# A change to a kernel

A Trainium2 kernel in raw Bass. Each change is traced through the code before it is run; then its result is given, and at the end why.

## The inputs

From the reference program:

~~~python
D_MODEL = 1024
BATCH = 1
SEQ = 2048
DEPTH = 1
CHUNK = 64
N_META = 16
N_MIXERS = 3
POOL_WINDOWS = (2, 4, 8, 16)
N_POOL_GROUPS = len(POOL_WINDOWS)
POOL_GROUP = D_MODEL // N_POOL_GROUPS
N_HEADS = 8
HEAD_DIM = D_MODEL // N_HEADS
KV_LATENT = D_MODEL // 4
IDX_HEADS = 8
IDX_DIM = 64
TOPK_MAX = 256
Q_BLOCK = 128
CONV_WIDTH = 3
D_FF = -(-8 * D_MODEL // (3 * 256)) * 256
B_PROJ = D_MODEL + KV_LATENT + IDX_HEADS * IDX_DIM + IDX_DIM + IDX_HEADS
ALPHA = (2.0 * DEPTH) ** 0.25
BETA = (8.0 * DEPTH) ** -0.25
LN_EPS = 1e-5
kernel_name = "hybrid_pool_dsa_shortconv_deepnorm_trunk"
_drawn_inputs = setup_inputs
def setup_inputs(seed: int = 0) -> dict:
    key = jax.random.key(seed)
    ks = iter(jax.random.split(key, 32))
    n_a, n_b, n_c = _n_of_kind(0), _n_of_kind(1), _n_of_kind(2)
    def nrm(shape, scale):
        return jax.random.normal(next(ks), shape, jnp.float32) * scale
    def near_one(shape):
        return 1.0 + nrm(shape, 0.02)
    d = D_MODEL
    return {
        "x": nrm((BATCH, SEQ, d), 1.0),
        "meta": nrm((N_META, d), 1.0),
        "a_w_in": nrm((n_a, d, d), d ** -0.5),
        "a_w_group": nrm((n_a, N_POOL_GROUPS, POOL_GROUP, POOL_GROUP), POOL_GROUP ** -0.5),
        "a_scale": near_one((n_a, d)),
        "a_w_out": nrm((n_a, d, d), BETA * d ** -0.5),
        "b_w_in": nrm((n_b, d, B_PROJ), d ** -0.5),
        "b_w_uk": nrm((n_b, N_HEADS, HEAD_DIM, KV_LATENT), HEAD_DIM ** -0.5),
        "b_w_uv": nrm((n_b, N_HEADS, KV_LATENT, HEAD_DIM), KV_LATENT ** -0.5),
        "b_w_out": nrm((n_b, d, d), BETA * d ** -0.5),
        "c_w_in": nrm((n_c, d, 3 * d), d ** -0.5),
        "c_conv": nrm((n_c, CONV_WIDTH, d), CONV_WIDTH ** -0.5),
        "c_w_out": nrm((n_c, d, d), BETA * d ** -0.5),
        "ln_mix_g": near_one((DEPTH, d)),
        "ln_mix_b": nrm((DEPTH, d), 0.02),
        "ffn_w_gu": nrm((DEPTH, d, 2 * D_FF), d ** -0.5),
        "ffn_w_down": nrm((DEPTH, D_FF, d), BETA * D_FF ** -0.5),
        "ln_ffn_g": near_one((DEPTH, d)),
        "ln_ffn_b": nrm((DEPTH, d), 0.02),
    }
def setup_inputs(seed=0):
    import zlib
    import numpy as np
    out = dict(_drawn_inputs(seed))
    spreads = {}
    factors = {'meta': 8.0, 'a_scale': 6.832, 'ln_mix_b': 2.743, 'ln_ffn_g': 2.882, 'ln_ffn_b': 2.903}
    for name, (base, spread) in spreads.items():
        noise = np.random.default_rng([zlib.crc32(name.encode()), seed]).standard_normal(out[name].shape)
        drawn = base * np.exp(spread * noise) if base else spread * noise
        out[name] = __import__('jax').numpy.asarray(drawn.astype(out[name].dtype))
    for name, factor in factors.items():
        out[name] = (out[name] * factor).astype(out[name].dtype)
    return out
~~~

## The kernel

This version passes the check below. Parts that the changes do not touch are left out, as marked.

~~~python
import functools
import math
from contextlib import ExitStack
import concourse.bass as bass
from concourse import mybir
F32 = mybir.dt.float32
F32R = mybir.dt.float32r
ALU = mybir.AluOpType
ACT = mybir.ActivationFunctionType
P = 128
TOK = 512
CW = 256
# ... lines 13 to 18 left out
H = max(WINDOWS)
KB = 1024
NP = 7
def trunk(nc, x, x_t, meta_t, w_in, first_t, second_t, w_group_t, w_out, mix_g, mix_b, w_gu, w_down, ffn_g, ffn_b,
          out, fold_dram, h_dram, hf_dram, af_dram, wt_dram, a22_dram, ft_dram):
    SEQ, D = x.shape
    N_META = meta_t.shape[2]
    JF = w_gu.shape[0]
    KT = D // P
    BLOCKS = SEQ // TOK
    TT = TOK // P
    PAIRS = D // CW
    HALVES = D // TOK
    KC = KT // 2
    MIXC = KT // KC
    CHUNK = KT * CW
    assert KT == 8 and PAIRS == GROUPS == TT == HALVES * MIXC and N_META == H and CHUNK == KC * TOK == 2 * D
# ... lines 36 to 45 left out
    def c_in(h, i):
        return MIX0 + h * HALF_CHUNKS + i
# ... lines 48 to 59 left out
    Q = 32
    QT = P // Q
    assert QT == 4 and D // QT == KT * Q
# ... lines 63 to 65 left out
    with ExitStack() as ctx:
        def sb(name, shape, dt=F32):
            return ctx.enter_context(nc.sbuf_tensor(name, shape, dt))
        def sem(name):
            return ctx.enter_context(nc.semaphore(name))
# ... lines 71 to 76 left out
        mov = [at(f"mov{n}", R0 + off * KB, [P, KT, 2, TOK], F32R) for n, off in enumerate((32, 0))]
        ring = [[at(f"ring{h}{n}", R0 + off * KB, [P, 2, KC, TOK], F32R) for n, off in enumerate(offs)]
                for h, offs in enumerate(((32, 48), (16, 0)))]
        group_t = at("group_t", R0, [P, GROUPS, 2, TOK], F32R)
        idle = at("idle", R0 + 16 * KB, [P, TOK], F32R)
        first = at("first", R0 + 18 * KB, [P, 3 * KT + 2 * TOK])
        second = at("second", R0 + 24 * KB, [P, 2 * TOK])
        fold_st = at("fold_st", R0 + 64 * KB, [P, GROUPS, 2, D])
        d11, d21, d12, e3, d22 = (at(f"d{n}", R0 + (64 + 8 * n) * KB, [P, KC, TOK]) for n in range(5))
# ... lines 86 to 93 left out
        hist = at("hist", G0 + 5 * KB, [P, KT, H])
        meta_sb = at("meta_sb", G0 + 6 * KB, [P, KT, N_META])
        meta_rows = at("meta_rows", G0 + 7 * KB, [P, CW])
        zm = [at(f"zm{n}", off, [P, TT, D]) for n, off in enumerate((Z0, N0))]
        gb = at("gb", GB0, [P, 2, D])
        meta_s = at("meta_s", N0, [P, KT, P], F32R)[:]
        st_mix = [at(f"st_mix{n}", R0 + off * KB, [P, 4, KC, P]) for n, off in enumerate((80, 88))]
        ss_mix = at("ss_mix", R0 + 96 * KB, [P, 4, KC, P])
        nat_gu = at("nat_gu", N0, [P, 2, QT, D // QT])
        st_gu = at("st_gu", Z0, [P, 4, KC, P])
        ss_gu = at("ss_gu", Z0 + 8 * KB, [P, 4, KC, P])
        FA_AT = (32, 48, 64, 80, 96, 0, 16)
        fa = [[at(f"fa{i}", R0 + FA_AT[i] * KB, [P, 2, TT, KC, P], F32R) for i in range(NP)]]
        fa.append([at("fb0", Z0, [P, 2, TT, KC, P], F32R)])
        fa[1] += [at(f"fb{i}", R0 + FA_AT[i - 1] * KB, [P, 2, TT, KC, P], F32R) for i in range(1, NP)]
        fs = [at(f"fs{n}", off, [P, TT, KC, P]) for n, off in enumerate((N0, V0, G0))]
        wf = at("wf", W0, [P, 8, 2, KC, P], F32R)
        wr = at("wr", X0, [P, 2, 4, KC * P])
        u2 = [at(f"u2{n}", off, [P, TOK]) for n, off in enumerate((X0 + 16 * KB, X0 + 18 * KB, X0 + 20 * KB, G0 + 8 * KB))]
        wt = at("wt", X0 + 16 * KB, [P, 3, KC * P])
# ... lines 114 to 118 left out
        dt_raw = [at(f"dt_raw{e}", off, [P, 4, TOK // 2]) for e, off in enumerate((GB0, V0))]
        dt_t = [at(f"dt_t{e}", off + 4 * KB, [P, 4, TOK // 2]) for e, off in enumerate((GB0, V0))]
# ... lines 121 to 131 left out
        ident = sb("ident", [P, P])
        parts = sb("parts", [P, N_META])
        mix_gb_sb = sb("mix_gb_sb", [P, 2 * KT])
# ... lines 135 to 142 left out
        acc = ctx.enter_context(nc.psum_tensor("acc", [P, 6, TOK], F32))
        turn = ctx.enter_context(nc.psum_tensor("turn", [P, 2, TOK], F32))
# ... lines 145 to 148 left out
        z_landed = [[sem(f"z_landed{e}{j}") for j in range(TT)] for e in range(2)]
# ... lines 150 to 154 left out
        rows_stored = [[sem(f"rows_stored{e}{j}") for j in range(TT)] for e in range(2)]
# ... lines 156 to 159 left out
        pair_landed = [sem("pair_landed0"), sem("pair_landed1")]
        st_stored = [sem("st_stored0"), sem("st_stored1")]
# ... lines 162 to 174 left out
        mix_gb_kept = sem("mix_gb_kept")
# ... lines 176 to 206 left out
        d_lo_ready = sem("d_lo_ready")
# ... lines 208 to 212 left out
        added = sem("added")
# ... lines 214 to 220 left out
        normed = sem("normed")
# ... lines 222 to 227 left out
        turn_done = sem("turn_done")
        turn_taken = sem("turn_taken")
        ss_made = sem("ss_made")
# ... lines 231 to 254 left out
        group_sb = zm[0][:, 0:2, :].rearrange("p a d -> p (a d)")
        scale_sb = first[:, 0:KT]
        mix_g_sb, mix_b_sb = (mix_gb_sb[:, n * KT:(n + 1) * KT] for n in range(2))
        FINE = 2
# ... lines 259 to 271 left out
        def group_raw(n):
            return (first[:, 3 * KT:3 * KT + TOK], second[:, TOK:], group_sb[:, GROUP_PIECE[n]])[n]
        def wout_raw(grp, e, cols):
            if grp == 0 and (e, cols.start) == (0, 0):
                return first[:, 3 * KT + TOK:]
# ... lines 277 to 279 left out
        def x_raw(b, i):
            return zm[0][:, i] if b == 0 and i >= 2 else nat[:, i % 2]
        def raw_of(c, slot):
            return raw_first[:] if c == c_in(0, 0) else raw[:, slot]
        def after_fold(c):
            return c - (GROUPS - 1)
        LAST = BLOCKS - 1
        LAST_HALF = LAST // 2
        MIX_END = c_mix(LAST_HALF, NP - 1) + 1
        def mov_of(b):
            return mov[b in (1, 2)]
# ... lines 291 to 297 left out
        A_BANK = (acc[:, 4, :], acc[:, 5, :], turn[:, 0, :], turn[:, 1, :])
# ... lines 299 to 304 left out
        def added_by(h, t, m):
            return h * HALF_ADDS + ADDED[t] + (2 if t == 3 else 1) * (m + 1)
# ... lines 307 to 311 left out
        def out_is_done(eng, h, t, m):
            if m < TT - 1:
                eng.wait_ge(out_done, (NP * h + t) * (TT - 1) + m + 1)
            else:
                eng.wait_ge(chunk_done, mix_done(h, t))
        def bank(n, which):
            return acc[:, 3 * (n % 2) + which, :]
# ... lines 319 to 331 stand in the diff
        def form_place(q):
            half, i = form_of(q)
            return fa[1][0] if q == NP else fa[half][i]
        FS_SLOT = (1, 2, 1, 2, 1, 2, 1, 0, 1, 0, 1, 0, 1, 0)
        def fs_uses(q):
            return FS_SLOT[:q].count(FS_SLOT[q])
        def fs_holder(q):
# ... lines 339 to 347 left out
        FORM_HI.update({(HALF_UNITS - 1, place): NP + q for place, q in ((1, 2), (3, 3), (5, 4), (6, 5))})
# ... lines 349 to 354 left out
        TF_STEP = [{n: v for v, n in enumerate(units)} for units in TF_UNITS]
# ... lines 356 to 364 left out
        def turned_in(n):
            step, at_ = (n - TURN0) // 3, (n - TURN0) % 3
            return (TT + step, 2 * at_) if n >= TURN0 and step < TT and at_ < 2 else (None, None)
# ... lines 368 to 372 left out
        def down_bank(k):
            return acc[:, k % 8, :] if k % 8 < 6 else turn[:, k % 8 - 6, :]
# ... lines 375 to 379 left out
        def _(sp):
            def load_chunk(c, slot, src):
                if c == c_in(0, 1):
                    sp.wait_ge(wout_lo_ready, wout_before(GROUPS))
                elif c > c_in(0, 1):
                    sp.wait_ge(w_lo_ready, after_fold(c - 2))
                for t in (2, 3, 5, 6):
                    if c == c_mix(0, t):
                        sp.wait_ge(ft_stored, 16 * KC)
                src = src.rearrange("p a b -> p (a b)")
                sp.dma_start(raw_of(c, slot)[:, 0:src.shape[1]], src).then_inc(raw_landed[slot], 16)
# ... lines 391 to 400 left out
            def load_x(b, i):
                if b == 1 and i < 2:
                    sp.wait_ge(x_lo_ready, i + 1)
                elif b:
# ... lines 405 to 408 left out
            def load_z(b, j):
                e = b % 2
                if b >= 2:
                    sp.wait_ge(rows_stored[e][j], 16)
                    sp.wait_ge(turn_done, TT * (j + 1))
                elif not e:
# ... lines 415 to 418 left out
                sp.dma_start(zm[e][:, j, :], x_rows[:, b * TT + j, :]).then_inc(z_landed[e][j], 16)
            def store_h(b, j):
                sp.wait_ge(normed, b * TT + (LAST_ROWS.index(j) if b == LAST else j) + 1)
                sp.dma_start(h_rows[:, b * TT + j, :], zm[b % 2][:, j, :]).then_inc(rows_stored[b % 2][j], 16)
# ... lines 423 to 432 left out
            def store_fold(grp):
                sp.wait_ge(fold_a_staged, grp + 1)
                sp.wait_ge(fold_b_staged, grp + 1)
                for ct in range(2):
                    k = 2 * ORDER.index(grp) + ct
                    dst = fold_dram.rearrange("(n c) p k t -> c k p n t", n=HALVES)[k // KC, k % KC]
                    src = fold_st[:, grp, ct, :].rearrange("p (n t) -> p n t", n=HALVES)
                    sp.dma_start(dst, src).then_inc(fold_stored[grp % 2], 16)
            def load_group2():
                sp.dma_start(group_sb[:, GROUP_PIECE[2]], w_group_t).then_inc(group2_landed, 16)
            def w_down_cols(w, step):
                half = slice(step % 2 * (TOK // 2), (step % 2 + 1) * (TOK // 2))
                return w[:, :, step // 2, half].rearrange("b p n -> p b n")
            def load_tform(e, v):
                if v:
                    sp.wait_ge(tf_made[e], 4 * v)
                elif e == 0:
                    for j in LAST_ROWS[0:2]:
                        sp.wait_ge(rows_stored[1][j], 2 * 16)
# ... lines 452 to 454 left out
            def store_tform(e, v):
                sp.wait_ge(tf_made[e], 4 * (v + 1))
                sp.dma_start(w_down_cols(wt_dram, e * TF_COUNT[0] + v), dt_t[e][:]).then_inc(tf_stored[e], 16)
            def load_pair(pi, a):
                half, j = pi // TT, pi % TT
                if pi == TT:
                    sp.wait_ge(fa_lo, NP)
# ... lines 462 to 472 stand in the diff
                    for n in range(2):
                        sp.wait_ge(st_stored[n], 16 * TT // 2 * (half + 1))
                    sp.wait_ge(ss_stored, 16 * TT * (half + 1))
                if FS_SLOT[q] == 1 and q >= NP:
                    sp.wait_ge(tf_stored[1], 16 * TF_COUNT[1])
                if fs_holder(q) is not None:
                    sp.wait_ge(fa_lo, fs_holder(q) + 1)
                elif q < 2:
# ... lines 481 to 490 left out
            def load_unit(n):
                if n == 0:
                    sp.wait_ge(w_lo_ready, after_fold(MIX_END - 2))
                elif n == 1:
# ... lines 495 to 510 left out
            def store_s(j):
                sp.wait_ge(s_made, 4 * j + 4)
                for t, src in ((3, sx[:, 0]), (5, sx[:, 1]), (2, sa[:, 0]), (4, sa[:, 1])):
                    sp.dma_start(af_dram[t, :, :, j, :].rearrange("m p t -> p m t"),
                                 src.rearrange("p h t -> p (h t)").rearrange("p (m t) -> p m t", t=P)
                                 ).then_inc(s_stored, 16)
            def load_dw(t, q):
# ... lines 518 to 524 left out
                if blk is None:
                    tforms_stored(sp)
                src = w_down[blk] if blk is not None else wt_dram[{2: 2, 3: 0, 5: 1, 6: 3}[t]]
                sp.dma_start(dwr[:, w % 2, 0:n, :], src[:, DP[q]:DP[q] + n, :]).then_inc(dwr_landed[w % 2], 16)
# ... lines 529 to 538 left out
            def load_mgb():
                sp.wait_ge(fa_lo, 2 * NP)
                for n, v in enumerate((mix_g, mix_b)):
# ... lines 542 to 564 left out
            sp.dma_start(first[:], first_t).then_inc(first_landed, 16)
# ... lines 566 to 573 left out
            load_chunk(c_in(0, 0), 0, w_in[0])
# ... lines 575 to 577 left out
            load_chunk(c_in(0, 1), 1, w_in[1])
            store_fold(1)
            def load_in(h, i):
                load_chunk(c_in(h, i), c_in(h, i) % 2, w_in[i])
            def load_mix(h, t):
                load_chunk(c_mix(h, t), c_mix(h, t) % 2, mix_weights(t))
# ... lines 584 to 590 left out
            load_in(0, 2)
            store_ft(0)
            load_ft(1)
            load_in(0, 3)
# ... lines 595 to 601 left out
            load_mix(0, 0)
            load_z(1, 0)
            load_z(1, 1)
            load_mix(0, 1)
            load_z(1, 2)
            load_z(1, 3)
            load_mix(0, 2)
            load_x(2, 0)
            load_x(2, 1)
            load_mix(0, 3)
            load_mix(0, 4)
            load_x(2, 2)
            load_mix(0, 5)
            load_x(2, 3)
            load_mix(0, 6)
            load_in(1, 0)
            load_x(3, 0)
            load_x(3, 1)
# ... lines 620 to 641 stand in the diff
            load_mix(1, 3)
            load_form(2)
            load_mix(1, 4)
            load_form(3)
            load_mix(1, 5)
            load_mix(1, 6)
            load_form(4)
# ... lines 649 to 654 left out
            for n in range(UNITS):
# ... lines 656 to 675 left out
                if turned_in(n + 1)[1] == 0:
                    load_pair(turned_in(n + 1)[0], 1)
                if turned_in(n)[1] == 0:
                    load_pair(turned_in(n)[0], 0)
# ... lines 680 to 708 left out
            for k in range(DSTEPS):
# ... lines 710 to 720 left out
                if k == MT:
                    sp.wait_ge(g_first_stored, 16)
                    sp.wait_ge(s_made, 4)
                    for q, v in enumerate((ffn_g, ffn_b)):
# ... lines 725 to 727 left out
                elif 3 <= k < 7:
# ... lines 729 to 746 left out
        def _(pool):
            def sub(out_, a, b):
                return nc.gpsimd.tensor_tensor(out_, a, b, ALU.subtract)
            def rstd_of(s):
                pool.wait_ge(var_ready, s + 1)
                if s:
                    pool.wait_ge(normed, s * TT)
# ... lines 754 to 781 left out
            def pair_sums(pi):
                st, ss = st_of(pi), ss_of(pi)
                if pi == 0:
                    pool.wait_ge(d_lo_ready, NP)
                pool.wait_ge(turn_taken, 2 * (4 * pi + 4))
# ... lines 787 to 789 left out
                nc.gpsimd.tensor_tensor(ss[:, 0], a21, a22, ALU.add).then_inc(ss_made, 1)
                sub(ss[:, 2], a11, a21).then_inc(ss_made, 1)
                pool.wait_ge(ss_made, 4 * pi + 1)
                sub(ss[:, 1], ss[:, 0], a11).then_inc(ss_made, 1)
                pool.wait_ge(ss_made, 4 * pi + 3)
                sub(ss[:, 3], a12, ss[:, 1]).then_inc(ss_made, 1)
                pool.wait_ge(ss_made, 4 * pi + 4)
# ... lines 797 to 832 left out
            nc.gpsimd.memset(ident[:], 0.0).then_inc(ident_zero, 1)
            pool.wait_ge(ident_zero, 1)
            nc.gpsimd.affine_select(out=ident[:], in_=ident[:], compare_op=ALU.not_equal, fill=1.0, base=0,
                                    pattern=[[-1, P]], channel_multiplier=1).then_inc(ident_ready, 1)
            pool.wait_ge(ident_ready, 1)
            nc.gpsimd.tensor_tensor(parts[:], ident[:, 0:N_META], ident[:, LO_AT:LO_AT + N_META], ALU.add).then_inc(ident_ready, 1)
# ... lines 839 to 842 left out
            for k in range(KC):
# ... lines 844 to 878 left out
                nc.gpsimd.tensor_tensor(zz, zz, hs[:, m % 2], ALU.add).then_inc(h2_added, 1)
            for r in range(2 * MT):
                pool.wait_ge(var_ready, BLOCKS + r + 1)
                nc.gpsimd.tensor_tensor(rstd[:, r:r + 1], var_eps[:, r:r + 1], minus_half[:, 0:1], ALU.pow
                                        ).then_inc(rstd_ready, 1)
        @block.tensor
        def _(pe):
# ... lines 886 to 901 stand in the diff
                    for k in range(KT):
                        if before is not None and m == 0:
                            before(k)
                        for n3, (a, v) in enumerate(PARTS):
                            mm = nc.tensor.matmul(acc[:, 2 * banks + m, :], w[:, a, k, m * P:(m + 1) * P],
                                                  x_of[:, k, v, :], start=k == 0 and n3 == 0,
# ... lines 908 to 915 stand in the diff
                pe.wait_ge(d_lo_ready, NP * h + t + 1)
                w = split[:, c % 2].rearrange("p s (k n) -> p s k n", n=TOK)
                for m in range(TT):
                    if t == 0 and h == 0 and m < 2:
# ... lines 920 to 926 stand in the diff
                        pe.wait_ge(added, added_by(h, 1, m))
                    elif t == 4:
                        pe.wait_ge(added, added_by(h, 3, m))
                    elif t == 6:
                        pe.wait_ge(added, added_by(h, 5, m))
                    bank_ = (A_BANK if t in (0, 1, 3, 4) else B_BANK)[m]
                    for k in range(KC):
                        for n3, (v, a) in enumerate(PARTS):
                            mm = nc.tensor.matmul(bank_, ring[h][t % 2][:, v, k, m * P:(m + 1) * P], w[:, a, k, :],
                                                  start=t in (0, 3) and k == 0 and n3 == 0,
                                                  stop=k == KC - 1 and n3 == 2, skip_group_check=True)
                    mm.then_inc(out_done if m < TT - 1 else chunk_done, 1)
            pe.wait_ge(idle_zero, 1)
            for _ in range(9):
                nc.tensor.matmul(turn[:, 1, :], idle[:, 0:P], idle[:], start=True, stop=True)
# ... lines 942 to 944 left out
            for grp in range(GROUPS):
                w = split[:, grp % 2].rearrange("p s (e n) -> p s e n", e=2)
                gt = group_t[:, grp].rearrange("p s (e c) -> p s e c", e=2)
                for ct in range(2):
# ... lines 949 to 951 left out
                    for e in range(2):
                        for n in range(HALVES):
                            part = wout_before(grp) + ((HALVES * e + n if grp < FINE else e) + 1)
                            for n3, (a, v) in enumerate(((0, 0), (1, 0), (0, 1))):
                                if ct == 0 and n3 == 0:
                                    pe.wait_ge(wout_hi_ready, part)
                                    pe.wait_ge(group_hi_ready, min(grp + 1, 3))
                                elif ct == 0 and n3 == 1:
                                    pe.wait_ge(group_lo_ready, min(grp + 1, 3))
                                elif ct == 0:
                                    pe.wait_ge(wout_lo_ready, part)
                                mm = nc.tensor.matmul(acc[:, 2 * (q % 3) + n, :], gt[:, a, e, ct * P:(ct + 1) * P],
                                                      w[:, v, e, n * TOK:(n + 1) * TOK],
                                                      start=e == 0 and n3 == 0, stop=e == 1 and n3 == 2)
                    mm.then_inc([fold_done, chunk_done][ct], 1)
            def meta_products(i):
                chunk_is_split(c_in(0, i))
# ... lines 969 to 972 left out
                for k in range(KT):
                    for a in range(2):
                        mm = nc.tensor.matmul(acc[:, 4, 0:CW], meta_s[:, k, :], w[:, a, k, :],
                                              start=k == 0 and a == 0, stop=k == KT - 1 and a == 1)
                mm.then_inc(meta_rows_done, 1)
            def meta_features(i):
# ... lines 979 to 983 left out
                for m in range(2):
                    mm = nc.tensor.matmul(acc[:, 5, m * H:(m + 1) * H], meta_rows[:, m * P:(m + 1) * P], parts[:],
                                          start=True, stop=True)
                mm.then_inc(meta_u_done, 1)
            def mixer_block(h):
                def x_is_split(k):
                    if k % 2 == 0:
                        pe.wait_ge(x_lo_ready, k // 2 + 1)
                for p, (e, i) in enumerate(STEPS):
                    b = 2 * h + e
                    first = h == 0 and e == 0
                    if p in (0, 2) and not (first and p == 0):
                        pe.wait_ge(x_lo_ready, b * PAIRS + PAIRS)
                    if first:
                        meta_products(i)
                    if p >= 2:
                        pe.wait_ge(u_staged, 2 * PAIRS * h + p - 1)
                    elif first:
# ... lines 1002 to 1012 stand in the diff
                mixer_block(h)
                for t in range(NP):
                    outward(h, t)
            def product(n, i):
                half = n // HALF_UNITS
                pe.wait_ge(wf_lo, NP * n + i + 1)
                if n == 0:
# ... lines 1020 to 1024 left out
                        pe.wait_ge(a22_landed, 16)
                if i == 0 and n >= 2:
                    if n % 2 == 0:
                        pe.wait_ge(gate_done, 4 * (n // 2 - 1) + 1)
                    else:
                        pe.wait_ge(up_done, 3 * (n // 2 - 1) + 1)
                elif i == 0:
# ... lines 1032 to 1038 stand in the diff
                    pe.wait_ge(b_seeded, n + 1)
                if i == 4:
                    pe.wait_ge(c_seeded, n + 1)
                if i == 6:
                    pe.wait_ge(c22_made, n + 1)
                dst = (bank(n, 0), bank_d, bank(n, 1), bank(n, 0), bank(n, 1), bank(n, 2), bank(n, 1))[i]
                slot = (NP * n + i) % 8
                for k in range(KC):
                    for n3, (a, v) in enumerate(PARTS):
                        mm = nc.tensor.matmul(dst, wf[:, slot, a, k, :], fa[half][i][:, v, :, k, :],
                                              start=i < 2 and k == 0 and n3 == 0, stop=k == KC - 1 and n3 == 2,
                                              skip_group_check=True)
                mm.then_inc(prod_done, 1)
# ... lines 1052 to 1054 left out
            for k in range(DSTEPS):
# ... lines 1056 to 1059 left out
                elif t == NP - 1:
                    pe.wait_ge(z_copied, MT + m + 1)
                elif t >= 2:
                    pe.wait_ge(taken, taken_by(t - 1, m))
                elif m == 3:
                    pe.wait_ge(up_done, 3 * 2 * JF)
                elif m == 0:
                    pe.wait_ge(gate_done, 4 * 2 * JF)
                elif m == 6:
                    pe.wait_ge(s5_taken, UNITS)
                for p in range(JF):
                    if m == 0:
                        pe.wait_ge(dw_lo, JF * t + p + 1)
                    slot = (JF * t + p) % 16
                    for n3, (v, a) in enumerate(PARTS):
                        mm = nc.tensor.matmul(down_bank(k), da[k % 3][:, v, p, :], dw[:, slot, a, :],
                                              start=t < NP - 1 and p == 0 and n3 == 0, stop=p == JF - 1 and n3 == 2,
                                         skip_group_check=True)
                    if m == MT - 1 and p < JF - 1:
                        mm.then_inc(dw_used, 1)
                mm.then_inc(down_done, 1)
        def dw_slot_free(eng, v):
            if v < 16:
                eng.wait_ge(prod_done, NP * UP_LAST + 2 + v // 4)
            elif (v - 16) % JF == JF - 1:
# ... lines 1085 to 1088 left out
        def _(act):
            def split_hi(c, slot, kn=CHUNK):
                act.wait_ge(raw_landed[slot], (c - slot) * 8 - 8 * (GROUPS - 2))
                act.wait_ge(chunk_done, used_up(c - 2))
                nc.scalar.copy(split[:, slot, 0, 0:kn], raw_of(c, slot)[:, 0:kn]).then_inc(w_hi_ready, 1)
            def x_hi(b, i):
                if b == 0 and i >= 2:
                    act.wait_ge(x_late_landed[i % 2], 16)
                else:
                    act.wait_ge(nat_landed[i % 2], 16 * (2 * b + i // 2 + 1) - (16 if b else 0))
                if i == 0 and b:
# ... lines 1100 to 1130 stand in the diff
                    store_turned(pi)
            def stage_u(b, i):
                act.wait_ge(chunk_done, in_done(b, i))
                if b or i:
                    act.wait_ge(d_ready, staged_by(b, i) - 1)
                nc.scalar.mul(staged(), pair(i % 2), 1.0 / WINDOWS[ORDER[i]]).then_inc(u_staged, 1)
            def d_hi(h, t):
# ... lines 1138 to 1155 left out
            def wout_hi(grp):
                for n, (e, cols) in enumerate(WOUT_PIECES[grp]):
                    if grp == 0 and n == 0:
                        act.wait_ge(first_landed, 16)
                    elif grp == 0:
# ... lines 1161 to 1184 left out
            split_hi(c_in(0, 0), 0)
# ... lines 1186 to 1189 left out
            split_hi(c_in(0, 1), 1)
# ... lines 1191 to 1196 left out
            def form_hi(q):
# ... lines 1198 to 1201 left out
                elif half and q > NP:
                    act.wait_ge(prod_done, NP * (HALF_UNITS - 1) + i)
                elif half:
                    for m in range(2):
                        act.wait_ge(st_stored[m], 16 * TT)
                    act.wait_ge(ss_stored, 16 * 2 * TT)
                elif i < 2:
                    act.wait_ge(chunk_done, in_done(LAST, PAIRS - 1))
                elif i == 2:
                    act.wait_ge(d_lo_ready, NP * LAST_HALF + 4)
                    act.wait_ge(sd_made, 7 * (LAST_HALF + 1))
                elif i < 5:
                    act.wait_ge(d_lo_ready, NP * LAST_HALF + (6 if i == 3 else NP))
                elif i == 5:
                    act.wait_ge(chunk_done, mix_done(LAST_HALF, NP - 2))
                else:
                    act.wait_ge(chunk_done, mix_done(LAST_HALF, NP - 1))
                nc.scalar.copy(form_place(q)[:, 0], fs[FS_SLOT[q]][:]).then_inc(fa_hi, 1)
            def unit_hi(n, i):
# ... lines 1221 to 1226 left out
                elif held < -4:
                    act.wait_ge(chunk_done, mix_done(LAST_HALF, NP - 2))
                else:
                    act.wait_ge(chunk_done, mix_done(LAST_HALF, NP - 1))
                nc.scalar.copy(wf[:, (NP * n + i) % 8, 0].rearrange("p k n -> p (k n)"), w_source(n, i)
                               ).then_inc(wf_hi, 1)
            def norm(s, j):
                act.wait_ge(shift_ready, s + 1)
                zz = zm[s % 2][:, j, :]
                nc.scalar.activation(zz, zz, ACT.Identity, bias=shift[:, j:j + 1],
                                     scale=rstd[:, j:j + 1]).then_inc(normed, 1)
            def mixer_block(h):
                for p, (e, i) in enumerate(STEPS):
                    b = 2 * h + e
                    c = c_in(h, 0) + {0: 1, 3: 2, 4: 3, 7: 4}.get(p, 0)
                    if c > c_in(h, 0) and c != c_in(0, 1):
                        split_hi(c, c % 2)
                    if p >= 1:
                        stage_u(2 * h + STEPS[p - 1][0], STEPS[p - 1][1])
# ... lines 1246 to 1264 stand in the diff
                    if c < MIX_END:
                        split_hi(c, c % 2)
                    if t == 0:
                        stage_u(2 * h + 1, PAIRS - 1)
                    if 1 <= t < NP - 1:
                        d_hi(h, t + 1)
                    if h == 0 and t in (0, 1, 2, 4):
# ... lines 1272 to 1285 left out
                    if t == NP - 1:
                        for j in range(TT if h == 0 else 2):
                            norm(2 * h, j)
# ... lines 1289 to 1295 left out
            def gate_out(jj, q, src):
# ... lines 1297 to 1300 left out
                elif q == 0 and jj:
# ... lines 1302 to 1305 left out
                nc.scalar.activation(g_of(jj)[:, q, :], src, ACT.Silu).then_inc(gate_done, 1)
# ... lines 1307 to 1316 left out
            def act_form_hi(k):
# ... lines 1318 to 1320 left out
                elif k == 2:
# ... lines 1322 to 1330 left out
            def new_form(n, place):
                if (n, place) in FORM_HI:
                    form_hi(FORM_HI[n, place])
            for n in range(UNITS):
# ... lines 1335 to 1342 left out
                if n == 0:
                    act.wait_ge(added, added_by(LAST_HALF, NP - 1, 1))
# ... lines 1345 to 1359 left out
                if n == 0:
                    norm(LAST - 1, 2)
                    norm(LAST - 1, 3)
                if n in (2, 3):
                    for j in LAST_ROWS[2 * (n - 2):2 * (n - 1)]:
                        norm(LAST, j)
# ... lines 1366 to 1368 left out
                if nxt:
# ... lines 1370 to 1373 left out
                    if turned_in(n)[1] == 2:
                        scale_turned(turned_in(n)[0], 0)
# ... lines 1376 to 1394 left out
                if turned_in(n)[1] == 2:
                    scale_turned(turned_in(n)[0], 1)
# ... lines 1397 to 1430 left out
        def _(dve):
            def split_lo(c, slot, kn=CHUNK):
                dve.wait_ge(w_hi_ready, after_fold(c))
                nc.vector.tensor_tensor(split[:, slot, 1, 0:kn], raw_of(c, slot)[:, 0:kn],
                                        f32(split[:, slot, 0, 0:kn]), ALU.subtract).then_inc(w_lo_ready, 1)
            def x_lo(b, i):
                dve.wait_ge(x_hi_ready, b * PAIRS + (i + 1))
                nc.vector.tensor_tensor(mov_of(b)[:, 2 * i:2 * i + 2, 1, :], x_raw(b, i).rearrange("p (k t) -> p k t", k=2),
                                        f32(mov_of(b)[:, 2 * i:2 * i + 2, 0, :]), ALU.subtract).then_inc(x_lo_ready, 1)
            LINKS = [1 + int(math.log2(w)) if w > 2 else 1 for w in (WINDOWS[g] for g in ORDER)]
            LINKS_BLOCK = sum(LINKS)
            def pool(b, i):
# ... lines 1443 to 1449 left out
                if b == 1 and i == 2:
                    dve.wait_ge(ft_made, 4 * KC)
                if b == 2 and i == 0:
                    dve.wait_ge(sd_made, 7)
                if b == 2 and i == 2:
                    dve.wait_ge(st_stored[0], 16 * TT // 2)
                    dve.wait_ge(ss_made, 4 * (TT - 1))
# ... lines 1457 to 1475 left out
            def d_sums(h, i):
                lo, hi = (slice(n * KC // 2, (n + 1) * KC // 2) for n in range(2))
                ks = (lo, hi)[i % 2]
                dve.wait_ge(d_ready, staged_by(2 * h + 1, i))
                if i == 0:
                    if h == 0:
                        dve.wait_ge(ft_stored, 16 * KC)
                    else:
                        dve.wait_ge(st_stored[1], 16 * TT // 2)
                        dve.wait_ge(ss_made, 4 * TT)
# ... lines 1486 to 1491 left out
                dve.wait_ge(d_lo_ready, NP * h + 1)
                nc.vector.tensor_tensor(d11[:, ks], d21[:, ks], d11[:, ks], ALU.subtract).then_inc(sd_made, 1)
            def d_s4(h):
                dve.wait_ge(sd_made, 7 * h + 6)
                dve.wait_ge(d_lo_ready, NP * h + 2)
                nc.vector.tensor_tensor(d12[:], d12[:], d11[:], ALU.subtract).then_inc(sd_made, 1)
            def d_lo(h, t):
                dve.wait_ge(d_hi_ready, NP * h + t + 1)
                nc.vector.tensor_tensor(ring[h][t % 2][:, 1], FORM_D[t][:], f32(ring[h][t % 2][:, 0]), ALU.subtract
                                        ).then_inc(d_lo_ready, 1)
            def row_half(h, t, m):
                e, cols = {1: (0, 0), 3: (1, 1), 4: (0, 1), 5: (1, 1), 6: (1, 0)}[t]
                return zm[e][:, m, cols * TOK:(cols + 1) * TOK]
            def add_rows(h, t, tiles=range(TT)):
# ... lines 1506 to 1512 stand in the diff
                        nc.vector.tensor_tensor(rows_, rows_, B_BANK[m], ALU.add).then_inc(added, 1)
                    else:
                        nc.vector.scalar_tensor_tensor(out=rows_, in0=rows_, scalar=ALPHA,
                                                       in1=(B_BANK if t == 6 else A_BANK)[m],
                                                       op0=ALU.mult, op1=ALU.add).then_inc(added, 1)
                    if t == 3:
                        dve.wait_ge(u2_copied, TT * h + m + 1)
                        nc.vector.tensor_tensor(A_BANK[m], u2[m][:], A_BANK[m], ALU.add).then_inc(added, 1)
            def rows_stats(h, t):
                e, cols = {1: (0, 0), 4: (0, 1), 5: (1, 1), 6: (1, 0)}[t]
                dve.wait_ge(added, added_by(h, t, TT - 1))
# ... lines 1524 to 1527 left out
            def aggregate(s):
                if s:
                    dve.wait_ge(normed, s * TT)
# ... lines 1531 to 1544 left out
            def wout_lo(grp):
                for n, (e, part) in enumerate(WOUT_PIECES[grp]):
                    dve.wait_ge(wout_hi_ready, wout_before(grp) + n + 1)
                    cols = slice(e * D + part.start, e * D + part.stop)
                    nc.vector.scalar_tensor_tensor(out=split[:, grp % 2, 1, cols], in0=wout_raw(grp, e, part),
# ... lines 1550 to 1563 left out
            nc.vector.tensor_copy(mix_gb_sb[:], first[:, KT:3 * KT]).then_inc(mix_gb_kept, 1)
# ... lines 1565 to 1573 left out
            split_lo(c_in(0, 0), 0)
# ... lines 1575 to 1578 left out
            split_lo(c_in(0, 1), 1)
# ... lines 1580 to 1583 left out
            def form_lo(q):
                dve.wait_ge(fa_hi, q + 1)
                nc.vector.tensor_tensor(form_place(q)[:, 1], fs[FS_SLOT[q]][:], f32(form_place(q)[:, 0]),
                                        ALU.subtract
                                        ).then_inc(fa_lo, 1)
            def unit_lo(n, i):
                dve.wait_ge(wf_hi, NP * n + i + 1)
# ... lines 1591 to 1596 stand in the diff
                    if c > c_in(h, 0) and c != c_in(0, 1):
                        split_lo(c, c % 2)
                    if p == 7:
                        d_sums(h, 0)
                        d_sums(h, 1)
                    if h and p == 0:
                        rows_stats(0, 6)
                        stats_are_done(1)
                        aggregate(1)
                    if p < 2:
                        x_lo(2 * h + 1, 2 * p)
                        x_lo(2 * h + 1, 2 * p + 1)
                    if h == 0 and p in (1, 2, 5, 6):
                        taken = (1, 2, 5, 6).index(p)
                        take_meta(taken)
                        dve.wait_ge(meta_u_taken, taken + 1)
# ... lines 1613 to 1620 stand in the diff
                for t in range(NP):
                    c = c_mix(h, t) + 1
                    if c < MIX_END:
                        split_lo(c, c % 2)
                    if t == 0:
                        d_lo(h, 1)
                        d_sums(h, 2)
# ... lines 1628 to 1656 left out
                    elif t in (1, 3, 4, 5) or h == 0 and t == 6:
# ... lines 1658 to 1664 left out
            def up_out(jj, q, src):
                dve.wait_ge(gate_done, 4 * jj + 4)
                nc.vector.tensor_tensor(g_of(jj)[:, q, :], g_of(jj)[:, q, :], src, ALU.mult).then_inc(up_done, 1)
# ... lines 1668 to 1682 left out
                nc.vector.tensor_tensor(dw[:, v % 16, 1, :], dwr[:, w % 2, v % JF % 2, :], f32(dw[:, v % 16, 0, :]),
                                        ALU.subtract).then_inc(dw_lo, 1)
            def new_form(n, place):
                if (n, place) in FORM_LO:
                    form_lo(FORM_LO[n, place])
            def turn_block(n, place):
                pi, step = turned_in(n)
                if pi is None:
                    return
                if step + place == 0:
                    dve.wait_ge(pair_landed[1], 16 * QT * (pi - TT + 1))
                    dve.wait_ge(st_stored[(pi - 1) % 2], 16 * ((pi + 1) // 2))
# ... lines 1695 to 1701 stand in the diff
                if n and nxt:
                    unit_lo(n + 1, 0)
                    new_form(n, 0)
                if n and gate:
                    dve.wait_ge(prod_done, NP * n)
                    up_out(jj - 1, 1, bank(n - 1, 1))
                if turned_in(n)[1] == 2:
# ... lines 1709 to 1716 left out
                if n == 0:
                    dve.wait_ge(added, added_by(LAST_HALF, NP - 1, 2))
# ... lines 1719 to 1724 left out
                elif nxt:
# ... lines 1726 to 1741 left out
                if gate:
# ... lines 1743 to 1746 left out
                    elif jj > JF + 1:
                        dve.wait_ge(a_stored[2], 16 * (jj - JF - 1))
                    elif jj:
# ... lines 1750 to 1752 left out
                    dst = g_of(jj)[:, 3, :]
                else:
                    if jj:
                        dve.wait_ge(up22_done, jj)
                    dst = up22[:]
                nc.vector.tensor_tensor(dst, s5[:], bank(n, 1), ALU.add).then_inc(c22_made, 1)
                if n == 0:
                    for q in range(4):
                        unit_lo(1, q)
                    rows_stats(LAST_HALF, 5)
                    rows_stats(LAST_HALF, 6)
# ... lines 1764 to 1789 left out
            dve.wait_ge(normed, BLOCKS * TT)
            def take(k):
# ... lines 1792 to 1799 left out
                src, dst = ((None, None), (z0[:, m, 0], z0[:, m, 0]), (z1[:, m, 0], z1[:, m, 0]),
# ... lines 1801 to 1809 left out
                nc.vector.tensor_tensor(dst, src, down_bank(k), ALU.add).then_inc(taken, 1)
# ... lines 1811 to 1827 left out
            def center(r, zz):
                for dst, src, cols in (((zz, zz, slice(0, D)),) if r < MT else
                                       ((zz[:, 0, :], c21(r - MT), slice(0, TOK)),
                                        (zz[:, 1, :], zz[:, 1, :], slice(TOK, D)))):
                    if r < MT:
                        dst = src = zz.rearrange("p h t -> p (h t)")
                    nc.vector.scalar_tensor_tensor(out=dst, in0=src, scalar=mv[:, r, 0:1], in1=gb[:, 0, cols],
# ... lines 1835 to 1934 left out
~~~

## The check

Each version is built for the chip and then run in the instruction-level simulator with its race detector on. The run must end, and the outputs must be finite and agree with the reference within bounds. A version can fail by a data race, a semaphore race, a deadlock, NaN or inf, wrong values, a read of memory that it has not written, or a refusal by the build. The simulator fills memory that was never written with NaN and refuses most reads of bytes that still belong to an earlier tile.

## Change 1, to the kernel above

~~~diff
--- before.py
+++ after.py
@@ -319,13 +319,13 @@
         bank_d = turn[:, 0, :]
         def st_of(pi):
             return st_mix[pi % 2] if pi < 4 else st_gu
-        def pair_rows(pi, a, kk):
-            return zm[a][:, pi].rearrange("p (r c) -> p c r", c=KT)[:, kk]
+        def pair_place(pi, a):
+            return zm[a][:, pi].rearrange("p (g n) -> p g n", g=QT) if pi < TT else nat_gu[:, a]
         TURN_ORDER = (0, 3, 1, 2)
-        def turned_block(n):
+        def turned_block(pi, n):
             a, kh = ((1, 0), (0, 0), (0, 1), (1, 1))[n]
-            src = nat_gu[:, a].rearrange("p g (r c) -> p g c r", c=KT)[:, :, kh * KC:(kh + 1) * KC]
-            return st_gu[:, n].rearrange("p k (g t) -> p g k t", t=Q), src
+            src = pair_place(pi, a).rearrange("p g (r c) -> p g c r", c=KT)[:, :, kh * KC:(kh + 1) * KC]
+            return st_of(pi)[:, n].rearrange("p k (g t) -> p g k t", t=Q), src
         HF_OF = (0, 3, 4, 1, 5, 6, 2)
         def form_of(q):
             return (0, q) if q < NP else (1, (q - NP - 1) % NP)
@@ -462,11 +462,14 @@
                     for e in range(2):
                         for row in range(TT):
                             sp.wait_ge(rows_stored[e][row], 2 * 16)
-                else:
+                elif pi > TT:
                     sp.wait_ge(turn_done, TT * pi)
+                else:
+                    sp.wait_ge(rows_stored[a][pi], 16)
                 src = h_dram.rearrange("(h a j g t) (q c) -> h j a g q t c", h=2, a=2, j=TT, g=QT, q=QT)[half, j, a]
                 for n in range(QT):
-                    sp.dma_start(nat_gu[:, a, n], src[n]).then_inc(pair_landed[a], 16)
+                    sp.dma_start(pair_place(pi, a)[:, n], src[n]
+                                 ).then_inc(z_landed[a][pi] if pi < TT else pair_landed[a], 16)
             def load_form(q):
                 half, i = form_of(q)
                 if q % NP == 0:
@@ -620,22 +623,30 @@
             load_in(1, 1)
             for j in range(TT):
                 store_h(0, j)
+            load_in(1, 2)
+            load_pair(0, 0)
+            load_pair(1, 0)
             load_x(3, 2)
             load_x(3, 3)
             for j in range(TT):
                 store_h(1, j)
-            load_in(1, 2)
+            load_pair(0, 1)
+            load_pair(1, 1)
+            load_pair(2, 0)
+            load_pair(2, 1)
+            load_in(1, 3)
+            load_pair(3, 0)
+            load_pair(3, 1)
             load_z(2, 0)
             load_z(3, 0)
-            load_in(1, 3)
             load_z(2, 1)
             load_z(3, 1)
+            load_mix(1, 0)
             load_z(2, 2)
             load_z(3, 2)
-            load_mix(1, 0)
+            load_mix(1, 1)
             load_z(2, 3)
             load_z(3, 3)
-            load_mix(1, 1)
             load_mix(1, 2)
             load_form(0)
             load_form(1)
@@ -886,16 +897,7 @@
             PARTS = ((0, 1), (0, 0), (1, 0))
             def chunk_is_split(c):
                 pe.wait_ge(w_lo_ready, after_fold(c))
-            def turn_part(pi, k):
-                part = TT * pi + k
-                if k == 0:
-                    pe.wait_ge(normed, TT + pi + 1)
-                if part >= 2:
-                    pe.wait_ge(turn_taken, 2 * (part - 1))
-                for n, (a, kk) in enumerate(((1, k), (0, k), (0, KC + k), (1, KC + k))):
-                    mm = nc.tensor.transpose(turn[:, k % 2, n * P:(n + 1) * P], pair_rows(pi, a, kk), ident[:])
-                mm.then_inc(turn_done, 1)
-            def hidden(c, x_of, slot, banks, before=None, between=None):
+            def hidden(c, x_of, slot, banks, before=None):
                 chunk_is_split(c)
                 w = split[:, slot].rearrange("p s (k n) -> p s k n", n=CW)
                 for m in range(2):
@@ -908,8 +910,6 @@
                                                   stop=k == KT - 1 and n3 == 2)
                     if m == 1:
                         mm.then_inc(chunk_done, 1)
-                    if between is not None:
-                        between(m)
             def outward(h, t):
                 c = c_mix(h, t)
                 chunk_is_split(c)
@@ -920,7 +920,6 @@
                         pe.wait_ge([meta_rows_staged, meta_u_taken][m], PAIRS)
                     elif t == 0 and h:
                         pe.wait_ge(added, added_by(h - 1, 4, m))
-                        pe.wait_ge(turn_taken, 2 * TT * TT)
                     elif t == 1:
                         pe.wait_ge(u2_seeded, TT * h + m + 1)
                     elif t == 3:
@@ -1002,11 +1001,7 @@
                         pe.wait_ge([fold_a_staged, fold_b_staged][i], GROUPS)
                     else:
                         pe.wait_ge(added, added_by(h - 1, 6, 2 * i + 1))
-                    def turn_two(m):
-                        turn_part(p - 1, 2 * m)
-                        turn_part(p - 1, 2 * m + 1)
-                    hidden(c_in(h, i), mov_of(b), c_in(h, i) % 2, p % 2, x_is_split if first and p == 0 else None,
-                           turn_two if h and 1 <= p <= TT else None)
+                    hidden(c_in(h, i), mov_of(b), c_in(h, i) % 2, p % 2, x_is_split if first and p == 0 else None)
                     if first:
                         meta_features(i)
             for h in range(2):
@@ -1032,7 +1027,7 @@
                     pe.wait_ge(added, added_by(LAST_HALF, 6, 0 if n == 0 else TT - 1))
                 if i == 1:
                     if n == 0:
-                        pe.wait_ge(turn_taken, 2 * TT * TT)
+                        pe.wait_ge(added, added_by(LAST_HALF, 4, 2))
                     else:
                         pe.wait_ge(s5_taken, n)
                 if i == 2:
@@ -1100,31 +1095,16 @@
                     act.wait_ge(chunk_done, (GROUPS, in_done(1, PAIRS - 1), mix_done(0, NP - 1))[b - 1])
                 nc.scalar.copy(mov_of(b)[:, 2 * i:2 * i + 2, 0, :], x_raw(b, i).rearrange("p (k t) -> p k t", k=2)
                                ).then_inc(x_hi_ready, 1)
-            def take_turn(pi, k):
-                part = TT * pi + k
-                act.wait_ge(turn_done, part + 1)
-                if k == 0 and pi < 2:
-                    act.wait_ge(d_lo_ready, NP)
-                if k == 0 and pi >= 2:
-                    act.wait_ge(st_stored[pi % 2], 16 * (pi // 2))
-                    act.wait_ge(ss_made, 4 * (pi - 1))
-                if part == 0:
-                    act.wait_ge(mix_gb_kept, 1)
-                for n, kk in enumerate((k, KC + k)):
-                    nc.scalar.activation(st_of(pi)[:, 2 * n:2 * n + 2, k, :],
-                                         turn[:, k % 2, 2 * n * P:2 * (n + 1) * P].rearrange("p (b t) -> p b t", t=P),
-                                         ACT.Identity, bias=mix_b_sb[:, kk:kk + 1], scale=mix_g_sb[:, kk:kk + 1]
-                                         ).then_inc(turn_taken, 1)
-                if k == KC - 1:
-                    store_turned(pi)
             def store_turned(pi):
                 act.wait_ge(turn_taken, 2 * TT * (pi + 1))
                 nc.scalar.dma_start(pair_forms(pi)[:, 0:3, :], st_of(pi)[:, 1:4].rearrange("p f k t -> p f (k t)")
                                     ).then_inc(st_stored[pi % 2], 16)
             def scale_turned(pi, kh):
                 act.wait_ge(turn_done, TT * pi + 3 + kh)
+                if pi == 0:
+                    act.wait_ge(mix_gb_kept, 1)
                 for k in range(KC):
-                    both, kk = st_gu[:, 2 * kh:2 * kh + 2, k, :], kh * KC + k
+                    both, kk = st_of(pi)[:, 2 * kh:2 * kh + 2, k, :], kh * KC + k
                     nc.scalar.activation(both, both, ACT.Identity, bias=mix_b_sb[:, kk:kk + 1],
                                          scale=mix_g_sb[:, kk:kk + 1]).then_inc(turn_taken, 1)
                 if kh:
@@ -1246,19 +1226,16 @@
                     if b == 0:
                         stage_meta(i)
                     if h and 2 <= p <= TT + 1:
-                        take_turn(p - 2, 2)
-                        take_turn(p - 2, 3)
-                    if h and 1 <= p <= TT:
-                        take_turn(p - 1, 0)
-                        take_turn(p - 1, 1)
+                        scale_turned(p - 2, 0)
+                        scale_turned(p - 2, 1)
                     if p >= 6:
                         d_hi(h, p - 6)
                     if p < 2:
                         x_hi(2 * h + 1, 2 * p)
                         x_hi(2 * h + 1, 2 * p + 1)
-                    if h and p < 2:
-                        norm(1, 2 * p)
-                        norm(1, 2 * p + 1)
+                    if h and p == 0:
+                        for j in range(TT):
+                            norm(1, j)
             def mixer_products(h):
                 for t in range(NP):
                     c = c_mix(h, t) + 1
@@ -1506,7 +1483,7 @@
                 for m in tiles:
                     rows_ = row_half(h, t, m)
                     if t in (1, 3):
-                        dve.wait_ge(z_landed[t // 3][m], 16 * (h + 1))
+                        dve.wait_ge(z_landed[t // 3][m], 16 * (1 + (QT + 1) * h))
                     out_is_done(dve, h, t, m)
                     if t == 5:
                         dve.wait_ge(added, added_by(h, 3, m))
@@ -1591,6 +1568,17 @@
                 s = (NP * n + i) % 8
                 nc.vector.tensor_tensor(wf[:, s, 1].rearrange("p k n -> p (k n)"), w_source(n, i),
                                         f32(wf[:, s, 0]).rearrange("p k n -> p (k n)"), ALU.subtract).then_inc(wf_lo, 1)
+            def turn_pair(pi):
+                if pi < 2:
+                    dve.wait_ge(d_lo_ready, NP)
+                else:
+                    dve.wait_ge(st_stored[pi % 2], 16 * (pi // 2))
+                    dve.wait_ge(ss_made, 4 * (pi - 1))
+                for step, n in enumerate(TURN_ORDER):
+                    if step % 2 == 0:
+                        dve.wait_ge(z_landed[1 - step // 2][pi], 16 + 16 * QT)
+                    dst, src = turned_block(pi, n)
+                    nc.vector.transpose(dst, src).then_inc(turn_done, 1)
             def mixer_block(h):
                 for p, (e, i) in enumerate(STEPS):
                     c = c_in(h, 0) + {0: 1, 3: 2, 4: 3, 7: 4}.get(p, 0)
@@ -1613,8 +1601,12 @@
                     if h == 0 and p == 1:
                         for n in range(2):
                             dve.wait_ge(fold_stored[n], 16 * GROUPS)
+                    if h and p in (4, 5):
+                        turn_pair(p - 2)
                     if p >= 1:
                         pool(2 * h + STEPS[p - 1][0], STEPS[p - 1][1])
+                    if h and p in (1, 2):
+                        turn_pair(p - 1)
                     if p == 6:
                         d_lo(h, 0)
             def mixer_products(h):
@@ -1695,7 +1687,7 @@
                     dve.wait_ge(ss_made, 4 * pi)
                 elif step + place == 2:
                     dve.wait_ge(pair_landed[0], 16 * QT * (pi - TT + 1))
-                dst, src = turned_block(TURN_ORDER[step + place])
+                dst, src = turned_block(pi, TURN_ORDER[step + place])
                 nc.vector.transpose(dst, src).then_inc(turn_done, 1)
             for n in range(UNITS):
                 jj, gate, nxt = n // 2, n % 2 == 0, n + 1 < UNITS
~~~

### Trace

1. Hunks in order.
- `pair_rows` becomes `pair_place`: `zm[a][:, pi]` for pi<4, `nat_gu[:, a]` otherwise. `turned_block` takes pi and writes `st_of(pi)`.
- `load_pair` for pi<4 waits `rows_stored[a][pi]` and increments `z_landed[a][pi]`.
- The SP list is reordered and gains eight pair loads.
- PE loses `turn_part`, `between` and the `turn_taken` wait in `outward`. `product` now waits on `added`.
- ACT loses `take_turn`; `scale_turned` serves every pi. All four `norm(1, j)` move to p=0.
- The DVE `z_landed` threshold is now `16 * (1 + (QT + 1) * h)`. `turn_pair` is added at p=1,2,4,5, and `turn_block` passes pi.

2. Shapes and content. `zm[a][:, pi]` is [128,1024] and becomes [128,4,256]; `[:, n]` is [128,256], the size of `src[n]`, 4x32x256, as with `nat_gu`. Partition q*32+t, slot g holds row g*32+t, columns q*256..+255. In `turned_block` the column is q*256+r*8+c. After 32x32 transposes, partition q*32+r at k holds column (q*32+r)*8+c, which is p*8+kk. The old `"p (r c) -> p c r"` with r=128 gives the same column. Each 32x32 block stays inside one quadrant and the operands are fp32 SBUF, legal for VectorE. Layout agrees.

3. Is `zm[a][:, pi]` free when the pair load writes it? `store_h` waits `normed`, reads the row and increments `rows_stored`; the load waits for 16. Normalising waits `shift_ready`, which follows the statistics reads. The DRAM source `[half, j, a]` is rows of block a, tile j: exactly that stored row. The full 16 means the store has landed, so the read-back is ordered.

4. Counts on `z_landed[e][j]`: 16 for the first z, 4*16 for the pair, 16 for `load_z(2/3, j)`. `turn_pair` waits 16+64=80; `add_rows` waits 16 for h=0 and 96 for h=1. Could the third load fill the 80? It waits `turn_done` 4*(j+1), which follows both 80-waits. Could the pair loads meet the h=0 wait of 16? They follow add, norm and store of the same rows, so that wait is already past. Each threshold is the sum of all increments so far, and each later load is held back until the earlier wait has passed, which also avoids the shared-semaphore trap of the Trainium skill's page on DMA.

5. Turn order (0,3,1,2): n=0 and n=3 are a=1, n=1 and n=2 are a=0. Step 0 waits `z_landed[1][pi]`, step 2 waits `z_landed[0][pi]`. `scale_turned(pi,0)` needs st 0 and 1, steps 0 and 2, done at 4pi+3: its wait. kh=1 needs steps 1 and 3, done at 4pi+4. `turn_taken` rises 2*KC=8 per pair, the same as the old 2 per part times 4, so `pair_sums` (8(pi+1)) and `store_turned` hold. `turn_done` still rises 4 per pair, so `load_pair(5)` at 20 is unaffected.

6. Reuse of `st_mix` at R0+80/88 KB, shared with d12 and e3. For pi<2 the DVE waits `d_lo_ready` 7, all half-0 forms read. pi=2 waits `st_stored[0]` 16 and `ss_made` 4; pi=3 waits `st_stored[1]` 16 and `ss_made` 8. The store waits for the ACT scaling, so ACT is finished too. `pool(2,2)` waits `st_stored[0]` 32 and `ss_made` 12; `d_sums(1,0)` waits `st_stored[1]` 32 and `ss_made` 16. All covered.

7. Can the queues close a cycle? `STEPS` is left out; the checks below hold by position p.
- ACT p=0 issues `norm(1,0..3)` after `x_hi`; DVE p=0 runs `aggregate(1)`, needing nothing later. `normed` reaches 8.
- SP: `store_h(0,*)` needs normed 4; `load_in(1,2)` needs the low split of chunk in(1,0), finished in half 0; `load_x(3,2)` needs x_lo at DVE p=0; `store_h(1,*)` needs normed 8. Pair loads 0 to 2 follow. `load_in(1,3)` needs the split at DVE p=0. Then come pair 3 and `load_z(2,0)` needing turn_done 4 from DVE p=1.
- DVE p=1: `pool` then `turn_pair(0)`, whose loads depend only on p=0 work.
- ACT p=2 `scale_turned(0)` needs DVE p=1. DVE p=2 `pool` needs `stage_u`, placed before `scale_turned` on ACT.
- DVE p=4 splits chunk in(1,3), loaded before any turn wait on SP, then `turn_pair(2)` needs ACT p=2 and Pool sums 0. ACT p=4 scaling needs that transpose. DVE p=5 `turn_pair(3)` needs ACT p=3.
- `load_mix(1,0)` follows turn_done 8 (DVE p=2) and is split at p=7; `load_mix(1,1)` follows turn_done 12 (p=4) and is split at t=0. `load_z(2,3)` needs 16, at p=5.
Each edge points to an earlier position, so no cycle appears.

8. PSUM waits that went away. `A_BANK[2]` and `[3]` are `turn` banks. In half 1 `outward` t=0 still waits `added_by(0, 4, m)`, the last A_BANK reader printed for half 0, and no transpose now uses `turn`. `bank_d` is `turn[:, 0]`, A_BANK[2]; `added_by(LAST_HALF, 4, 2)` is its last add, and PE already waited on the later `added_by(.., 6, 0)`. Banks are guarded.

9. `mix_gb_sb`: the ACT wait `mix_gb_kept` 1 moves to `scale_turned` at pi=0. For pi=0 it is waited in both kh calls, before use. `load_mgb` waits for `fa_lo` 14, as before. `ident` is still read through `parts`. No removed name has a printed remaining user.

10. Same-engine hazards on the DVE: `turn_pair` writes st and reads zm; neighbours `pool` and `x_lo` use other buffers, and `turn_pair` consumers wait semaphores. `add_rows` at h=1 follows load_z, itself after `turn_done`.

11. Weighing: no fault has been found. The riskiest new access is the pair load over `zm[a][:, pi]`, closed by `sp.wait_ge(rows_stored[a][pi], 16)` before and by `turn_done` plus the 96 threshold after. The remaining doubt is in left-out lines such as the Pool body. The forecast is a pass.

Verdict before the run: it passes the check (chance of passing: 88 in 100).

### Result

The version passed the check. It also gave the right result on a Trainium2 chip.

## Why change 1 passed

A near version failed with a semaphore race:

~~~text
SemaphoreRace: DVE (I-13131) waits for semaphore $139 pair_landed1 >= 64, which can be met by SP (I-288) (incremented it to 16), SP (I-289) (incremented it to 32), SP (I-290) (incremented it to 48), SP (I-291) (incremented it to 64) and also by SP (I-303) (incremented it to 144), SP (I-304) (incremented it to 160), SP (I-305) (incremented it to 176), SP (I-306) (incremented it to 192): on hardware the wait may pass after either.
~~~

From that version to this one:

~~~diff
--- before.py
+++ after.py
@@ -469,5 +469,6 @@
                 src = h_dram.rearrange("(h a j g t) (q c) -> h j a g q t c", h=2, a=2, j=TT, g=QT, q=QT)[half, j, a]
                 for n in range(QT):
-                    sp.dma_start(pair_place(pi, a)[:, n], src[n]).then_inc(pair_landed[a], 16)
+                    sp.dma_start(pair_place(pi, a)[:, n], src[n]
+                                 ).then_inc(z_landed[a][pi] if pi < TT else pair_landed[a], 16)
             def load_form(q):
                 half, i = form_of(q)
@@ -1483,5 +1484,5 @@
                     rows_ = row_half(h, t, m)
                     if t in (1, 3):
-                        dve.wait_ge(z_landed[t // 3][m], 16 * (h + 1))
+                        dve.wait_ge(z_landed[t // 3][m], 16 * (1 + (QT + 1) * h))
                     out_is_done(dve, h, t, m)
                     if t == 5:
@@ -1576,5 +1577,5 @@
                 for step, n in enumerate(TURN_ORDER):
                     if step % 2 == 0:
-                        dve.wait_ge(pair_landed[1 - step // 2], 16 * QT * (pi + 1))
+                        dve.wait_ge(z_landed[1 - step // 2][pi], 16 + 16 * QT)
                     dst, src = turned_block(pi, n)
                     nc.vector.transpose(dst, src).then_inc(turn_done, 1)
@@ -1682,9 +1683,9 @@
                     return
                 if step + place == 0:
-                    dve.wait_ge(pair_landed[1], 16 * QT * (pi + 1))
+                    dve.wait_ge(pair_landed[1], 16 * QT * (pi - TT + 1))
                     dve.wait_ge(st_stored[(pi - 1) % 2], 16 * ((pi + 1) // 2))
                     dve.wait_ge(ss_made, 4 * pi)
                 elif step + place == 2:
-                    dve.wait_ge(pair_landed[0], 16 * QT * (pi + 1))
+                    dve.wait_ge(pair_landed[0], 16 * QT * (pi - TT + 1))
                 dst, src = turned_block(pi, TURN_ORDER[step + place])
                 nc.vector.transpose(dst, src).then_inc(turn_done, 1)
~~~

The tightest place is the count that tells the DVE a pair's rows are back from DRAM. The SP issues `load_pair(0, 1)`, `load_pair(1, 1)` and `load_pair(2, 1)` with no `turn_done` wait between them, so several loads can be in flight.

In the near version all of them incremented `pair_landed[a]`. The DVE's `pair_landed1 >= 64` could be met by the increments to 16..64, or by later ones to 144..192. From the issue order those are likely pair 0's and pair 2's loads.

The message reports the race. The Trainium skill's DMA page gives the rule: when DMAs in flight share a semaphore, a later DMA's early completions can fill the count of an earlier one.

Here `.then_inc(z_landed[a][pi] if pi < TT else pair_landed[a], 16)` gives each side of each pair below `TT` its own semaphore. `z_landed[a][pi]` counts 16 for the first z load, 16 + 64 = 80 after the four pair DMAs, and 96 after the last z load. The waits are `16`, `16 + 16 * QT` and `16 * (1 + (QT + 1) * h)`.

The three stages do not overlap. The pair load waits `rows_stored[a][pi]`, reached only after the first wait has passed. The next `load_z` waits `turn_done` at `TT * (j + 1)`, reached after both 80-waits.

The trace in hindsight. The forecast was right. Step 4 decided it: 16, 80 and 96, with each stage held back until the earlier wait has passed.

Step 7 is false twice. "Pair loads 0 to 2 follow" `store_h(1,*)`: `load_pair(0, 0)` and `load_pair(1, 0)` are issued before `load_x(3, 2)` and those stores. "Each edge points to an earlier position": ACT at p=4 runs `scale_turned(2, ...)`, which needs `turn_pair(2)` at the same p=4 on the DVE. No cycle follows.

Step 10's "other buffers" is too broad for `pool`: `pool(2, 2)` waits `st_stored[0]` and `ss_made`, which step 6 itself counts as guarding reuse of the `st_mix` memory. Step 7's need for `load_x(3,2)` rested on left-out lines. The pass settles the open doubt about the Pool body for the checker, and the chip run gave the right result.

To carry over. When a change lets several DMA loads be in flight on one semaphore, check for each wait whether a later load's increments could also meet its threshold. A semaphore reused by successive loads needs each later load held back until the earlier wait has passed, or until the increments which that wait counts have landed.
